# A change to a kernel

A Trainium2 kernel in Tile. Each change is traced through the code before it is run; then its result is given, and at the end why.

## The inputs

From the reference program:

~~~python
D_MODEL = 1024
BATCH = 1
SEQ = 256
DEPTH = 2
N_HEADS = 16
HEAD_DIM = D_MODEL // N_HEADS
N_KV_GROUPS = 4
HEADS_PER_GROUP = N_HEADS // N_KV_GROUPS
N_BRANCH = 3
CMP_LEN = 32
CMP_STRIDE = 16
CMP_HIDDEN = 4 * HEAD_DIM
SLC_LEN = 64
SLC_TOP_N = 16
WINDOW = 512
Q_BLOCK = 64
D_FF = 2816
CONV_WIDTH = 3
RMS_EPS = 1e-6
NEG_INF = -1e30
FORCE_SCORE = 1e30
GRID_W = 64
CTX_LEN = 256
N_MIXERS = 3
Q_BLOCK_2 = 128
ROPE_BASE = 10000.0
NORM_EPS = 1e-6
DIFF_DH = 64
DIFF_HEADS = D_MODEL // (2 * DIFF_DH)
GQA_DH = 128
GQA_HEADS = D_MODEL // GQA_DH
GQA_KV_HEADS = max(GQA_HEADS // 4, 1)
GQA_GROUP = GQA_HEADS // GQA_KV_HEADS
GLA_HEADS = 4
GLA_DK = D_MODEL // 2
GLA_DV = D_MODEL
GLA_DK_H = GLA_DK // GLA_HEADS
GLA_DV_H = GLA_DV // GLA_HEADS
GLA_GATE_RANK = 16
GLA_TAU = 16.0
GLA_CHUNK = 64
FFN_HIDDEN = ((8 * D_MODEL // 3 + 255) // 256) * 256
N_A = len(range(0, DEPTH, N_MIXERS))
N_B = len(range(1, DEPTH, N_MIXERS))
N_C = len(range(2, DEPTH, N_MIXERS))
def setup_inputs(seed=0):
    out = dict(first_inputs(seed))
    for name, value in second_inputs(seed + 1).items():
        if name != "x":
            out[name + "_2"] = value
    return out
def setup_inputs(seed=0):
    import zlib
    import numpy as np
    out = dict(_drawn_inputs(seed))
    spreads = {}
    factors = {'ada_b': 2.814,
     'kv_norm_g': 3.07,
     'kv_ada_b': 8.0,
     'cmp_pos': 3.199,
     'ada_b_2': 5.0,
     'norm1_g_2': 8.0,
     'norm2_g_2': 8.0,
     'diff_q_norm_2': 8.0,
     'diff_k_norm_2': 8.0,
     'diff_lambda_q1_2': 64.0,
     'diff_lambda_k1_2': 64.0,
     'diff_lambda_q2_2': 8.0,
     'diff_lambda_k2_2': 8.0,
     'diff_subln_2': 8.0,
     'gqa_q_norm_2': 8.0,
     'gqa_k_norm_2': 8.0}
    for name, (base, spread) in spreads.items():
        noise = np.random.default_rng([zlib.crc32(name.encode()), seed]).standard_normal(out[name].shape)
        drawn = base * np.exp(spread * noise) if base else spread * noise
        out[name] = jnp.asarray(drawn.astype(out[name].dtype))
    for name, factor in factors.items():
        out[name] = (out[name] * factor).astype(out[name].dtype)
    return out
~~~

## The kernel

This version passes the check below. Parts that the changes do not touch are left out, as marked.

~~~python
import math
from contextlib import ExitStack
import numpy as np
import concourse.bacc as bacc
import concourse.bass as bass
import concourse.tile as tile
from concourse import mybir
from concourse._compat import with_exitstack
from concourse.bass_utils import run_bass_kernel_spmd
from concourse.masks import make_identity
F32 = mybir.dt.float32
BF16 = mybir.dt.bfloat16
F32R = mybir.dt.float32r
AF = mybir.ActivationFunctionType
ALU = mybir.AluOpType
AX = mybir.AxisListType
PSUM = bass.MemoryType.PSUM
P = 128
D = 1024
KT = D // P
T = 256
TT = T // P
FF = 2816
NF = FF // P
EPS = 1e-6
LAMBDA_INIT = 0.8 - 0.6 * math.exp(0.0)
BIG = 1e30
NCMP = 15
COLS = {}
ROWS = {}
def _register(table, names):
    at = 0
    for name, width in names:
        table[name] = (at, width)
        at += width
    return at
NCOL = _register(COLS, [
    ("norm_g", 96), ("kv_norm", 8), ("norm1", 16), ("norm2", 16),
    ("conv", 24), ("ada_b", 144), ("kv_ada_b", 16), ("ada_b2", 96), ("subln", 1), ("pos", 32), ("valid", 2),
])
NROW = _register(ROWS, [
    ("dq", 64), ("dk", 64), ("gq", 128), ("gk", 128), ("lq1", 64), ("lk1", 64), ("lq2", 64), ("lk2", 64),
])
CFG = {"rate": 1.4, "early": 40, "bfill": (5.2, 0.1, 2.6), "kvfill": 5.0, "nsa_fill": 2.6, "diff_fill": 1.0, "diff_mid": 3.0, "rates": {},
       "ctx_at": 0, "order": "a002 a010 a011 b00 b01 a012 a020 a021 a022 k0 k1 a100 a101 a102 a110 a111 a112 "
                             "b02 b03 b04 b05 a120 a121 a122 b10 b11 b12 b13 b14 b15"}
class Slots:
    def __init__(self, src, width=None, n=None):
        if width is None:
            self.parts = src
        else:
            n = n or src.shape[1] // width
            self.parts = [src[:, k * width:(k + 1) * width] for k in range(n)]
        self.i = 0
    def next(self):
        self.i += 1
        return self.parts[(self.i - 1) % len(self.parts)]
class Kern:
    def __init__(self, tc, ctx, I, out, dbg):
        self.tc, self.nc, self.I, self.out, self.dbg = tc, tc.nc, I, out, dbg or {}
        pool = lambda name, bufs, **k: ctx.enter_context(tc.tile_pool(name=name, bufs=bufs, **k))
        self.cp = pool("consts", 1)
        self.rawp = pool("raw", 6)
        self.splitp = pool("split", 4)
        self.arena = pool("arena", 12)
# ... lines 66 to 83 left out
        self.nsa_fill = self.cfg["nsa_fill"]
        self.ahead = None
    def name(self, s):
        self.n += 1
        return f"{s}.{self.ph}.{self.n}"
    def ps(self, shape=(P, 512), tag="ps"):
        return self.psp.tile(list(shape), F32, tag=tag, bufs=6 if tag == "ps" else 2, name=self.name(tag))
    def chunk(self, dt=F32):
        return self.arena.tile([P, 2048], dt, tag="chunk", name=self.name("chunk"))
    def w(self, shape, tag, bufs=None, dt=F32):
        kw = {"bufs": bufs} if bufs else {}
        return self.wk.tile(list(shape), dt, tag=tag, name=self.name(tag), **kw)
    def col(self, name, i=0, n=None):
        at, width = COLS[name]
        n = width if n is None else n
        return self.cols[:, at + i:at + i + n]
    def row(self, name):
        at, width = ROWS[name]
        return self.rows[:, at:at + width]
    def setup(self):
        nc, I = self.nc, self.I
        self.cols = self.cp.tile([P, NCOL], F32, name="cols")
        self.x = self.cp.tile([P, TT, D], F32, name="x")
        self.xc = self.cp.tile([P, TT, D], F32, name="xc")
        nc.sync.dma_start(self.x, I["x"])
        self.srow(0)
        nc.sync.dma_start(self.cols, I["cols"])
        self.ident = self.cp.tile([P, P], F32, name="ident")
        make_identity(nc, self.ident)
        self.epsd = self.cp.tile([P, 1], F32, name="epsd")
        nc.vector.memset(self.epsd, D * EPS)
        self.nhalf = self.cp.tile([P, 16], F32, name="nhalf")
        nc.vector.memset(self.nhalf, -0.5)
    def tick(self, n=1):
        if self.started:
            self.credit += self.cfg["rates"].get(self.ph, self.cfg["rate"]) * n
        for _ in range(2):
            nxt = self.fetched[3] if self.fetched else self.queue[0][3] if self.queue else None
            if self.hold or nxt is None or self.credit < len(nxt):
                return
            self.credit -= len(nxt)
            self.step()
    def fetch(self):
        if not self.queue:
            return None
        src, j, key, conds, vs = self.queue.pop(0)
        return self.raw_half(src[j]), j, key, conds, vs
    def step(self):
        nc = self.nc
        raw, j, key, conds, vs = self.fetched or self.fetch()
        self.fetched = self.fetch()
        if not vs:
            vs.extend(self.cp.tile([P, KT], F32, name=self.name("vec")) for _ in conds)
        for (cond, bias), v in zip(conds, vs):
            junk = self.w([P, D], "vjunk", bufs=1, dt=BF16)
            nc.vector.scalar_tensor_tensor(junk, raw, 1.0, self.srow(cond), op0=ALU.mult, op1=ALU.mult,
                                           accum_out=v[:, j:j + 1])
        if j == KT - 1:
            for i, ((cond, bias), v) in enumerate(zip(conds, vs)):
                nc.vector.tensor_tensor(v, v, bias, op=ALU.add)
                self.vec[key, i] = v
            self.vec[key] = True
    def need(self, key):
        n = 0
        while key not in self.vec:
            assert self.fetched or self.queue, key
            self.step()
            n += 1
        if n:
            self.forced.append((self.ph, key, n))
        return self.vec[key]
    def peek(self):
        if self.ahead is None and self.filler is not None:
            self.advance()
        return self.ahead
    def advance(self):
        ph, self.ph = self.ph, "ctx"
        try:
            self.ahead = next(self.filler)
        except StopIteration:
            self.ahead = self.filler = None
        self.ph = ph
    def fd(self, us):
        while us > 0 and self.peek() is not None:
            us -= self.ahead[1]
            self.advance()
    def fa(self):
        if self.side is not None:
            try:
                next(self.side)
                return
            except StopIteration:
                self.side = None
        nxt = self.peek()
        if nxt is not None and (nxt[0] == "a" or nxt[0] == "p" and self.run_p):
            self.advance()
    def raw_half(self, src):
        t = self.rawp.tile([P, 1024], F32, tag="raw", name=self.name("raw"))
        wdt = 1
        for z in src.shape[1:]:
            wdt *= z
        dst = t[:, :wdt]
        if len(src.shape) == 3:
            dst = dst.rearrange("p (a b) -> p a b", a=src.shape[1])
        self.nc.sync.dma_start(dst, src)
        return t
    def raw_slab(self, src):
        return [self.raw_half(src[:, 0:1024]), self.raw_half(src[:, 1024:2048])]
    def split(self, src, width=1024):
        hi = self.splitp.tile([P, 1024], F32R, tag="whi", name=self.name("whi"))
        lo = self.splitp.tile([P, 1024], F32R, tag="wlo", name=self.name("wlo"))
        self.nc.scalar.copy(hi[:, :width], src)
        self.nc.vector.tensor_tensor(lo[:, :width], src, hi[:, :width].bitcast(F32), op=ALU.subtract)
        return hi, lo
    def slab(self, src):
        if not isinstance(src, tuple):
            src = (src[:, 0:1024], src[:, 1024:2048])
        with self.tc.high_priority(offset=self.early):
            out = [self.split(self.raw_half(z)) for z in src]
        self.tick()
        return out
    def gemv(self, src, key, conds):
        vs = []
        self.queue.extend((src, j, key, conds, vs) for j in range(KT))
    def first_ffn(self, g, win):
        nc, I = self.nc, self.I
        srow = self.srow(0)
        xn = self.chunk().rearrange("p (t d) -> p t d", t=TT)
        for t in range(TT):
            r = self.norm_r(self.x, t)
            nc.scalar.activation(xn[:, t], self.x[:, t], AF.Copy, scale=r)
        xT = self.chunk().rearrange("p (k t) -> p k t", k=KT)
        for q in range(4):
            ps = self.ps([P, 2, T])
            for k in range(2):
                for t in range(TT):
                    kt = 2 * q + k
                    nc.tensor.transpose(ps[:, k, t * P:(t + 1) * P], xn[:, t, kt * P:(kt + 1) * P], self.ident)
            nc.scalar.activation(xT[:, 2 * q:2 * q + 2], ps, AF.Copy, scale=math.sqrt(D))
        hi = self.chunk(F32R).rearrange("p (k t) -> p k t", k=KT)
        lo = self.chunk(F32R).rearrange("p (k t) -> p k t", k=KT)
        ab = self.cp.tile([P, KT, 2], F32, name=self.name("AB"))
        ws, pss = [], []
        def unit(s, k):
            ks = slice(k * P, (k + 1) * P)
            for half in range(2):
                whi, wlo = ws[s][half]
                out = pss[s][half]
                mm = nc.tensor.matmul
                mm(out, whi[:, ks], hi[:, k], start=(k == 0), stop=False)
                mm(out, whi[:, ks], lo[:, k], start=False, stop=False)
                mm(out, wlo[:, ks], hi[:, k], start=False, stop=(k == KT - 1))
        done = 0
        for item in "AAWAWAWAWAAA":
            if item == "W":
                s = len(ws)
                whi, wlo = self.chunk(F32R), self.chunk(F32R)
                for half in range(2):
                    c = slice(half * 1024, (half + 1) * 1024)
                    raw = self.raw_half(win[s][:, c])
                    nc.scalar.copy(whi[:, c], raw)
                    nc.vector.tensor_tensor(wlo[:, c], raw, whi[:, c].bitcast(F32), op=ALU.subtract)
                ws.append([(whi[:, h * 1024:(h + 1) * 1024], wlo[:, h * 1024:(h + 1) * 1024]) for h in range(2)])
                pss.append([self.ps([P, T], "ps" if s < 3 else "fps") for _ in range(2)])
                for k in range(done):
                    unit(s, k)
                continue
            k = done
            a, b = ab[:, k, 1:2], ab[:, k, 0:1]
            for v in range(2):
                raw = self.raw_half(I["ada_w"][v][k])
                junk = self.w([P, D], "vjunk", bufs=1, dt=BF16)
                nc.vector.scalar_tensor_tensor(junk, raw, 1.0, srow, op0=ALU.mult, op1=ALU.mult,
                                               accum_out=ab[:, k, v:v + 1])
            bb, ba = (self.col("ada_b", v * 8 + k, 1) for v in range(2))
            nc.vector.tensor_tensor(b, b, bb, op=ALU.add)
            nc.vector.tensor_scalar(a, a, ba, 1.0, op0=ALU.add, op1=ALU.add)
            nc.vector.tensor_tensor(a, a, g[:, k:k + 1], op=ALU.mult)
            tmp = self.w([P, T], "htmp", bufs=2)
            nc.vector.tensor_scalar(tmp, xT[:, k], a, b, op0=ALU.mult, op1=ALU.add)
            nc.scalar.copy(hi[:, k], tmp)
            nc.vector.tensor_tensor(lo[:, k], tmp, hi[:, k].bitcast(F32), op=ALU.subtract)
            done += 1
            for s in range(len(ws)):
                unit(s, k)
        hid = self.hid4()
        for s in range(4):
            self.swiglu(*pss[s], hid[s])
        self.hT = (hi, lo)
        return self.hT, hid
    def swiglu(self, gate, up, dst):
        nc = self.nc
        sg = self.w([P, T], "sg", bufs=2)
        nc.scalar.activation(sg, gate, AF.Silu)
        nc.vector.tensor_tensor(sg, sg, up, op=ALU.mult)
        self.put(dst, sg)
    def srow(self, cond):
        if cond not in self.srows:
            t = self.cp.tile([P, D], F32, name=f"srow{cond}")
            self.nc.sync.dma_start(t, self.I["crow"][cond:cond + 1, :].to_broadcast([P, D]))
            self.nc.scalar.activation(t, t, AF.Silu)
            self.srows[cond] = t
        return self.srows[cond]
    def ab(self, key_shift, key_scale, g, i=0):
        self.need(key_shift)
        self.need(key_scale)
        a = self.cp.tile([P, KT], F32, name=self.name("A"))
        self.nc.vector.scalar_tensor_tensor(a, self.vec[key_scale, i], 1.0, g, op0=ALU.add, op1=ALU.mult)
        return a, self.vec[key_shift, i]
    def grow(self, key, g=None, weight=1.0, i=0, tag="ps"):
        nc = self.nc
        self.need(key)
        v = self.vec[key, i]
        if g is not None:
            gc = self.w([P, KT], "gcol")
            nc.vector.scalar_tensor_tensor(gc, v, weight, g, op0=ALU.mult, op1=ALU.mult)
            v = gc
        ps = self.ps([KT, P], tag)
        nc.tensor.transpose(ps, v, self.ident)
        vt = self.w([P, P], "diag", bufs=4)[:KT]
        nc.scalar.copy(vt, ps)
        row = self.dram.tile([KT, P], F32, name=self.name("row"))
        nc.scalar.dma_start(row, vt)
        G = self.w([P, D], "G", bufs=2)
# ... lines 308 to 310 left out
    def rstd(self, ss, n, scale, eps_col=None, out=None):
        nc = self.nc
        v = self.w([P, n], "rv", bufs=4)
        if eps_col is None:
            nc.vector.tensor_scalar(v, ss, scale, EPS, op0=ALU.mult, op1=ALU.add)
        else:
            nc.vector.scalar_tensor_tensor(v, ss, scale, eps_col, op0=ALU.mult, op1=ALU.add)
        r = out if out is not None else self.w([P, n], "rr", bufs=4)
        nc.gpsimd.tensor_tensor(r, v, self.nhalf[:, 0:n], op=ALU.pow)
        return r
    def stats(self, x, t):
        nc = self.nc
        junk = self.w([P, 512], "junk", bufs=1, dt=BF16)
        ss = self.w([P, 2], "ss", bufs=4)
        for c in range(2):
            nc.scalar.activation(junk, x[:, t, c * 512:(c + 1) * 512], AF.Square, accum_out=ss[:, c:c + 1])
        return ss
    def rsum(self, ss):
        g = self.nc.gpsimd
        r = self.w([P, 1], "rr", bufs=4)
        v = self.w([P, 1], "rv", bufs=4)
        g.tensor_tensor(v, ss[:, 0:1], self.epsd, op=ALU.add)
        g.tensor_tensor(v, v, ss[:, 1:2], op=ALU.add)
        g.tensor_tensor(r, v, self.nhalf[:, 0:1], op=ALU.pow)
        return r
    def norm_r(self, x, t):
        return self.rsum(self.stats(x, t))
    def boundary(self, x, ab, post=None, f1=0.0, f2=0.0, f3=0.0):
        diags = []
        for t in range(TT):
            if post is not None:
                post(t)
            diags.append(self.norm_r(x, t))
        self.hold = True
        self.fd(f1)
        gen = self.norm_T(x, diags, ab, "ps")
        next(gen)
        self.fd(f2)
        for _ in gen:
# ... lines 350 to 352 left out
        return self.hT
    def norm_T(self, x, diags, ab, tag, step_kt=False):
        nc = self.nc
        hi = self.chunk(F32R).rearrange("p (k t) -> p k t", k=KT)
        lo = self.chunk(F32R).rearrange("p (k t) -> p k t", k=KT)
        step = 4 if tag == "ps" else 1
        rb = None
        for base in range(0, 4, step):
            pss = [self.ps(tag=tag) for _ in range(step)]
            ks = range(2 * base, 2 * (base + step))
            for t in range(TT):
                for kt in ks:
                    p = pss[kt // 2 - base]
                    o = (kt % 2) * T + t * P
                    nc.tensor.transpose(p[:, o:o + P], x[:, t, kt * P:(kt + 1) * P], self.ident)
            if rb is None:
                yield
                rp = self.ps([P, T], tag)
                for t in range(TT):
                    nc.tensor.matmul(rp[:, t * P:(t + 1) * P], diags[t].to_broadcast([P, P]), self.ident,
                                     start=True, stop=True)
                rb = self.w([P, T], "rb", bufs=1)
                nc.scalar.activation(rb, rp, AF.Copy, scale=math.sqrt(D))
                if callable(ab):
                    ab = ab()
                a, b = ab
            for kt in ks:
                if step_kt:
                    yield
                src = pss[kt // 2 - base][:, (kt % 2) * T:(kt % 2 + 1) * T]
                tmp = self.w([P, T], "htmp", bufs=2)
                nc.vector.scalar_tensor_tensor(tmp, src, a[:, kt:kt + 1], rb, op0=ALU.mult, op1=ALU.mult)
                nc.scalar.activation(hi[:, kt, :], tmp, AF.Identity, bias=b[:, kt:kt + 1])
                nc.vector.scalar_tensor_tensor(lo[:, kt, :], tmp, b[:, kt:kt + 1], hi[:, kt, :].bitcast(F32),
                                               op0=ALU.add, op1=ALU.subtract)
            if base + step < 4:
                yield
        self.hT = (hi, lo)
    def hid8(self):
        hi = self.chunk(F32R).rearrange("p (k t) -> p k t", k=8)
        lo = self.chunk(F32R).rearrange("p (k t) -> p k t", k=8)
        return [(hi[:, k, :], lo[:, k, :]) for k in range(8)]
    def hid4(self):
        c = self.chunk(F32R).rearrange("p (k t) -> p k t", k=8)
        return [(c[:, k, :], c[:, 4 + k, :]) for k in range(4)]
    def put(self, dst, src, scale=None):
        nc = self.nc
        hi, lo = dst
        if scale is None:
            nc.scalar.copy(hi, src)
            nc.vector.tensor_tensor(lo, src, hi.bitcast(F32), op=ALU.subtract)
        else:
            nc.scalar.activation(hi, src, AF.Copy, scale=scale)
            nc.vector.scalar_tensor_tensor(lo, src, scale, hi.bitcast(F32), op0=ALU.mult, op1=ALU.subtract)
    def mm3(self, out, shi, slo, mhi, mlo, first, last):
        mm = self.nc.tensor.matmul
        mm(out, shi, mhi, start=first, stop=False)
        mm(out, shi, mlo, start=False, stop=False)
        mm(out, slo, mhi, start=False, stop=last)
    def b_tile(self, ps, h, w):
        hhi, hlo = h
        whi, wlo = w
        for kt in range(KT):
            self.mm3(ps, whi[:, kt * P:(kt + 1) * P], wlo[:, kt * P:(kt + 1) * P], hhi[:, kt, :], hlo[:, kt, :],
                     kt == 0, kt == KT - 1)
    def a_step(self, acc, kx, w, first, last, t):
        mm = self.nc.tensor.matmul
        khi, klo = kx
        whi, wlo = w
        sl = slice(t * P, (t + 1) * P)
        for c in range(len(acc)):
            cs = slice(c * 512, (c + 1) * 512)
            mm(acc[c], khi[:, sl], whi[:, cs], start=first, stop=False)
            mm(acc[c], khi[:, sl], wlo[:, cs], start=False, stop=False)
        for c in range(len(acc)):
            cs = slice(c * 512, (c + 1) * 512)
            mm(acc[c], klo[:, sl], whi[:, cs], start=False, stop=last)
    def a_block(self, tiles, src, tag="ps", label=None):
        acc = [self.ps(tag=tag) for _ in range(TT)]
        for s in range(2):
            for half in range(2):
# ... lines 434 to 437 left out
                for k in range(2 * half, 2 * half + 2):
                    kt = 4 * s + k
                    ww = tuple(z[:, (k % 2) * 512:(k % 2 + 1) * 512] for z in w[half])
                    for t in range(TT):
                        self.a_step([acc[t]], tiles[kt], ww, kt == 0, kt == KT - 1, t)
        self.acc2 = acc
    def block(self, tiles, src):
        for _ in self.a_block(tiles, src):
            pass
        return self.acc2
    def proj_gen(self, tiles, src, pre, mid=None):
        pre()
        accs = [None, None]
        for s in range(2):
            for b in range(2):
                if s == 0:
                    accs[b] = [self.ps() for _ in range(TT)]
                elif b == 1 and mid is not None:
                    mid(accs[0])
                w = self.slab(src[2 * b + s])
                for half in range(2):
                    for k in range(2 * half, 2 * half + 2):
                        kt = 4 * s + k
                        ww = tuple(z[:, (k % 2) * 512:(k % 2 + 1) * 512] for z in w[half])
                        for t in range(TT):
                            self.a_step([accs[b][t]], tiles[kt], ww, kt == 0, kt == KT - 1, t)
                    yield
        self.acc4 = [[accs[0][t], accs[1][t]] for t in range(TT)]
    def proj(self, gen):
        for _ in gen:
            pass
        return self.acc4
    def ffn_in(self, h, src, dst, tag="ps", label=None):
        nc = self.nc
        if label is not None:
            yield label
        g, u = self.slab(src)
        ps = self.ps(tag=tag)
        self.b_tile(ps[:, 0:T], h, g)
        yield label
        self.b_tile(ps[:, T:2 * T], h, u)
        self.swiglu(ps[:, 0:T], ps[:, T:2 * T], dst)
    def ffn(self, h, win, wout, before_last, hid=None):
        acc = None
        ready = hid is not None
        if hid is None:
            hid = self.hid4()
        for j in range(0, NF, 4):
            n = min(4, NF - j)
            if j + n == NF:
                before_last()
            for k in range(0 if j == 0 and ready else n):
                for _ in self.ffn_in(h, win[j + k], hid[k]):
                    self.fa()
                self.fa()
            if acc is None:
                acc = [[self.ps() for _ in range(2)] for _ in range(TT)]
            last = j + n == NF
            if last:
                w = self.slab(wout[j // 2])
                for t in range(TT):
                    for k in range(n):
                        self.a_step(acc[t], hid[k], w[k], False, k == n - 1, t)
            else:
                for k in range(n):
                    if k % 2 == 0:
                        w = self.slab(wout[(j + k) // 2])
                    for t in range(TT):
                        self.a_step(acc[t], hid[k], w[k % 2], j + k == 0, False, t)
                    self.fa()
        return acc
    def post1(self, x, acc, G, t):
        nc = self.nc
        ss = self.w([P, 2], "ss", bufs=4)
        junk = self.w([P, 512], "junk", bufs=1, dt=BF16)
        for c in range(2):
            nc.scalar.activation(junk, acc[t][c], AF.Square, accum_out=ss[:, c:c + 1])
            nc.vector.tensor_tensor(acc[t][c], acc[t][c], G[:, c * 512:(c + 1) * 512], op=ALU.mult)
        r = self.rsum(ss)
        for c in range(2):
            xs = x[:, t, c * 512:(c + 1) * 512]
            nc.vector.scalar_tensor_tensor(xs, acc[t][c], r, xs, op0=ALU.mult, op1=ALU.add)
    def post2(self, x, src, G, t, cs):
        nc = self.nc
        for z, c in zip(src, cs):
            nc.vector.tensor_tensor(z, z, G[:, c * 512:(c + 1) * 512], op=ALU.mult)
        for z, c in zip(src, cs):
            xs = x[:, t, c * 512:(c + 1) * 512]
            nc.vector.tensor_tensor(xs, xs, z, op=ALU.add)
    def conv_mixer(self, h, before_last):
        nc, I = self.nc, self.I
# ... lines 529 to 532 left out
        for s in range(12):
            for half in self.slab(I["a_w_in"][s]):
                parts.append(half)
                if len(parts) < 3:
                    continue
# ... lines 538 to 546 left out
                y, z = sl.next(), sl.next()
                nc.vector.tensor_scalar(y, v, self.col("conv", 16 + j, 1), None, op0=ALU.mult)
                nc.vector.scalar_tensor_tensor(y[:, 1:], v[:, :T - 1], self.col("conv", 8 + j, 1), y[:, 1:],
                                               op0=ALU.mult, op1=ALU.add)
                nc.vector.scalar_tensor_tensor(y[:, 2:], v[:, :T - 2], self.col("conv", j, 1), y[:, 2:],
                                               op0=ALU.mult, op1=ALU.add)
                nc.vector.tensor_tensor(z, y, pb[:, 0:T], op=ALU.mult)
                self.put(hid[j], z)
# ... lines 555 to 557 left out
    def kv_proj(self, h):
        nc, I = self.nc, self.I
# ... lines 560 to 567 left out
        cts = Slots(r1[:, 1024:2048], T)
        nc.sync.dma_start(self.w2, I["cmp_w2"])
        k2 = self.chunk()
        self.kv2 = [k2[:, i * 1024:(i + 1) * 1024].rearrange("p (g t) -> p g t", g=4) for i in range(2)]
        for s in range(4):
            for half, w in enumerate(self.slab(I["kv_b"][s])):
# ... lines 574 to 584 left out
                nc.vector.tensor_copy(dst[64:128, 2 * gp + 1, 0:T - 1], ps[64:128, 1:T])
                nc.sync.dma_start(dst[64:128, 2 * gp, 0:T - 1], ct[0:64, 1:T])
                nc.sync.dma_start(dst[0:64, 2 * gp + 1, :], ct[64:128, :])
        acc = self.block(self.tiles_of(h), I["kv_v"])
        for t in range(TT):
            nc.scalar.copy(self.vn[:, t, :], acc[t])
    def kv_cmp(self):
        nc, I = self.nc, self.I
# ... lines 593 to 597 left out
        for i in range(2):
            for j in range(16):
                nc.scalar.activation(bt[:, j], self.kv2[i][:, :, 2 * j:2 * j + 16 * (NCMP - 1) + 1:16], AF.Identity,
                                     bias=self.col("pos", 16 * i + j, 1))
                if i == 1 and j % 4 == 3:
                    yield
            raws = self.raw_slab(I["cmp_w1"][2 * i]) + self.raw_slab(I["cmp_w1"][2 * i + 1])
            yield
            ps = self.ps([P, 2, n4])
            for m in range(2):
                for j in range(16):
                    o = (j % 4) * 256 + m * P
                    nc.tensor.matmul(ps[:, m, :], raws[j // 4][:, o:o + P], bt[:, j].rearrange("p g n -> p (g n)"),
                                     start=(j == 0), stop=(j == 15))
            tt = self.w([P, 512], "misc", bufs=1)
            t1 = tt[:, 0:2 * n4].rearrange("p (m n) -> p m n", m=2)
            t2 = tt[:, 256:256 + 2 * n4].rearrange("p (m n) -> p m n", m=2)
            nc.scalar.activation(t1, ps, AF.Square)
            nc.vector.tensor_scalar(t1, t1, 0.044715, 1.0, op0=ALU.mult, op1=ALU.add)
            nc.vector.tensor_tensor(t1, t1, ps, op=ALU.mult)
            nc.scalar.activation(t2, t1, AF.Tanh, scale=math.sqrt(2.0 / math.pi))
            nc.vector.scalar_tensor_tensor(t2, t2, 1.0, ps, op0=ALU.add, op1=ALU.mult)
            t2 = t2.rearrange("p m (g n) -> p m g n", g=4)
            yield
            yield
            if i == 0:
# ... lines 624 to 626 left out
                for par in range(2):
                    for gp in range(2):
                        for m in range(2):
                            nc.tensor.matmul(pk[64 * par:64 * par + 64, gp, :], self.w2[:, 0, m, :],
                                             hk[:, m, 2 * gp + par, :], start=(m == 0), stop=(m == 1))
                for par in range(2):
                    hs = slice(64 * par, 64 * par + 64)
                    nc.scalar.copy(self.kcT[hs, :, par, :], pk[hs])
            else:
                for rep in range(4):
                    nc.vector.tensor_scalar(pad[:, :, :, rep, 0:NCMP], t2, 0.5, None, op0=ALU.mult)
# ... lines 638 to 644 left out
        nc, I = self.nc, self.I
# ... lines 646 to 659 left out
        ps = self.ps([48, T])
        for kt in range(KT):
# ... lines 662 to 664 left out
        nc.scalar.activation(gt, ps, AF.Tanh, scale=0.5)
# ... lines 666 to 698 left out
        def cmp_T():
            for t, pc in enumerate(pcl):
                ps = self.ps([P, 4, P])
                for g in range(4):
                    par, gp = g % 2, g // 2
                    s0 = par * 8 + gp * 4
                    nc.tensor.transpose(ps[:, g, :], pc[:, s0:s0 + 4, :].rearrange("p a b -> p (a b)"), self.ident)
                nc.scalar.copy(pcT[:, :, t * P:(t + 1) * P], ps)
# ... lines 707 to 785 left out
        nc, I = self.nc, self.I
# ... lines 787 to 834 left out
    def tr_to(self, dst, src, nblk, tag="ps"):
        nc = self.nc
        ps = self.ps([P, nblk, P], tag)
        for j in range(nblk):
            nc.tensor.transpose(ps[:, j, :], src[:, j * P:(j + 1) * P], self.ident)
        nc.scalar.copy(dst, ps)
    def tiles_of(self, h):
        return [(h[0][:, kt, :], h[1][:, kt, :]) for kt in range(KT)]
# ... lines 843 to 857 left out
        def flush():
            for dst, o in pend:
                self.tr_to(dst, o, 4, tag)
        return flush
    def lam(self):
        nc = self.nc
        es = []
        for q, k in (("lq1", "lk1"), ("lq2", "lk2")):
            j = self.w([P, T], "htmp", bufs=2)[:, 0:64]
            s = self.cp.tile([P, 1], F32, name=self.name("ls"))
# ... lines 868 to 872 left out
        lam = self.cp.tile([P, 1], F32, name=self.name("lam"))
# ... lines 874 to 876 left out
        self.subl = self.cp.tile([P, 1], F32, name="subl")
# ... lines 878 to 931 left out
        def stage_d(h):
            ps = self.ps([P, T], tag)
            for t in range(TT):
                on, dg = state.pop(("o", h, t))
                nc.tensor.matmul(ps[:, t * P:(t + 1) * P], on, dg, start=True, stop=True)
            self.put(hid[h], ps, scale=self.subl)
# ... lines 938 to 950 left out
    def gqa_kv(self, tmp, outs, acc, keysT, vals, off, tabs, tag):
        nc = self.nc
        pend = []
        for t in range(TT):
            src = acc[t]
            nc.scalar.copy(vals[:, off // P + t, :], src[:, 256:512])
            o = self.head_norm(tmp, outs, src[:, 0:256], 2, 128, self.row("gk"), tabs[1] if tabs else None, t, None, True)
            pend.append((keysT[:, :, off + t * P:off + (t + 1) * P], o))
        def flush():
            for dst, o in pend:
                self.tr_to(dst, o, 2, tag)
        return flush
# ... lines 963 to 978 left out
        def stage_b(h, t):
            e, dg = state.pop((h, t))
            if t == 0:
                state["at", h] = ats.next().rearrange("p (k t) -> p k t", k=4)
            at = state["at", h]
            pt = self.ps([P, 4, P])
            for kb in range(4):
                nc.tensor.matmul(pt[:, kb, :], e[:, kb * P:(kb + 1) * P], dg, start=True, stop=True)
            nc.scalar.copy(at[:, :, t * P:(t + 1) * P], pt)
        def stage_c(h):
            at = state.pop(("at", h))
            o = self.ps([P, T])
            kvh = h // 4
            for kb in range(4):
                nc.tensor.matmul(o, vals[:, kb, kvh * P:(kvh + 1) * P], at[:, kb, :], start=(kb == 0), stop=(kb == 3))
            self.put(hid[h], o)
# ... lines 995 to 1003 left out
    def n1(self, l):
        return self.col("norm1", 8 * l, 8)
    def n2(self, l):
        return self.col("norm2", 8 * l, 8)
    def late_setup(self):
        nc, I = self.nc, self.I
        nc.sync.dma_start(self.xc, I["ctx"])
        self.rows = self.cp.tile([P, 384], F32, name="rows")
        nc.sync.dma_start(self.rows, I["rows"][:, 0:384].to_broadcast([P, 384]))
        self.lrows = self.w([P, 512], "misc", bufs=1)[:, 0:256]
        nc.sync.dma_start(self.lrows, I["rows"][:, 384:640].to_broadcast([P, 256]))
        self.lam()
    def ctx_stream(self):
        nc, I = self.nc, self.I
# ... lines 1018 to 1021 left out
        ab = self.ab(("b", 0, 0), ("b", 0, 1), self.n1(0), i=1)
        for _ in self.norm_T(self.xc, diags, ab, tag):
# ... lines 1024 to 1028 left out
        rq = self.cp.tile([P, TT, 16], F32, name="rqc")
# ... lines 1030 to 1046 left out
        self.kvd = self.dram.tile([2, P, 2048], F32, name="kvd")
# ... lines 1048 to 1050 left out
        G = self.grow(("b", 0, 2), i=1)
# ... lines 1052 to 1056 left out
        ab = self.ab(("b", 0, 3), ("b", 0, 4), self.n2(0), i=1)
        yield "d", 1.7
        G = self.grow(("b", 0, 5), i=1)
        for _ in self.norm_T(self.xc, diags, ab, tag):
# ... lines 1061 to 1091 left out
        ab = self.ab(("b", 1, 0), ("b", 1, 1), self.n1(1), i=1)
        for _ in self.norm_T(self.xc, diags, ab, tag):
# ... lines 1094 to 1100 left out
    def dump(self, key, ap):
        if key in self.dbg:
            self.nc.sync.dma_start(self.dbg[key], ap)
    def queue_vecs(self):
        I = self.I
        def a(l, s, v):
            i = l * 9 + s * 3 + v
            self.gemv(I["ada_w"][i], ("a", l, s, v), [(0, self.col("ada_b", i * 8, 8))])
        def b(l, v):
            bias = self.col("ada_b2", (l * 6 + v) * 8, 8)
            conds = [(1, bias), (2, bias)] if (l == 0 or v < 2) else [(1, bias)]
            self.gemv(I["ada_w2"][l * 6 + v], ("b", l, v), conds)
        def kv(q):
            self.gemv(I["kv_ada_w"][q], ("kv", q), [(0, self.col("kv_ada_b", 8 * q, 8))])
        for item in self.cfg["order"].split():
            {"a": a, "b": b, "k": kv}[item[0]](*[int(z) for z in item[1:]])
    def run(self):
        nc, I = self.nc, self.I
# ... lines 1119 to 1126 left out
        for n, (l, s) in enumerate(seq):
            self.ph = f"a{l}{s}"
            got = {}
            def before_last():
                if n == self.cfg["ctx_at"]:
                    self.filler = self.ctx_stream()
                    self.fd(2.5)
                got["G"] = self.grow(("a", l, s, 2), gpost(l, s), (0.5 if s != 1 else 1.0) * math.sqrt(D))
                if (l, s) == (0, 2):
                    got["ab"] = self.ab(("kv", 0), ("kv", 1), self.col("kv_norm"))
                    got["ab2"] = self.ab(("a", 1, 0, 0), ("a", 1, 0, 1), gpre(1, 0))
                elif n + 1 < len(seq):
                    l2, s2 = seq[n + 1]
                    got["ab"] = self.ab(("a", l2, s2, 0), ("a", l2, s2, 1), gpre(l2, s2))
                else:
                    got["ab"] = self.ab(("b", 0, 0), ("b", 0, 1), self.n1(0))
            if s == 1:
                acc = self.conv_mixer(h, before_last) if l == 0 else self.nsa(h, before_last)
            else:
                f = l * 2 + (s // 2)
                acc = self.ffn(h, I["ffn_w_in"][f * NF:(f + 1) * NF], I["ffn_w_out"][f * 11:(f + 1) * 11], before_last,
                               hid if n == 0 else None)
            h = self.boundary(self.x, got["ab"], lambda t: self.post1(self.x, acc, got["G"], t), *self.cfg["bfill"])
            self.dump(f"x_{l}_{s}", self.x)
            if (l, s) == (0, 2):
# ... lines 1152 to 1162 left out
    def second(self, h):
        nc, I = self.nc, self.I
# ... lines 1165 to 1169 left out
        rq = self.cp.tile([P, TT, 16], F32, name="rqx")
# ... lines 1171 to 1180 left out
        kc, vc = self.chunk(), self.chunk()
        nc.sync.dma_start(kc, self.kvd[0])
        nc.sync.dma_start(vc, self.kvd[1])
        kc, vc = kc.rearrange("p (h t) -> p h t", h=8), vc.rearrange("p (t d) -> p t d", t=TT)
        hid = self.hid8()
# ... lines 1186 to 1189 left out
        def post_at(t, *cs):
            self.post2(self.x, [got["acc"][t][c] for c in cs], got["G"], t, cs)
        def pre(key, l, gn, n_):
            def f():
                got["G"] = self.grow(key)
                got["ab"] = self.ab(("b", l, gn), ("b", l, gn + 1), n_)
            return f
        def mid(b0):
            for t in range(TT):
                self.post2(self.x, [b0[t]], got["G"], t, [0])
        pg = self.proj_gen(hid, I["diff_w_out"], pre(("b", 0, 2), 0, 3, self.n2(0)), mid)
        for n, _ in enumerate(self.diff_attend(es, ats, ons, qT, rq, [(kc, vc), (kT, vals)], "ps", hid)):
            if n in (45, 46):
                next(pg)
            else:
                self.fd(self.cfg["diff_fill"])
        got["acc"] = self.proj(pg)
        h = self.boundary(self.x, got["ab"], lambda t: post_at(t, 1), *self.cfg["bfill"])
        self.dump("y_0_0", self.x)
        self.ph = "bffn0"
        def before_last():
            got["G"] = self.grow(("b", 0, 5))
            got["ab"] = self.ab(("b", 1, 0), ("b", 1, 1), self.n1(1))
        def post(t):
            post_at(t, 0, 1)
        got["acc"] = self.ffn(h, I["ffn_w_in"][4 * NF:5 * NF], I["ffn_w_out"][44:55], before_last)
        h = self.boundary(self.x, got["ab"], post, 1e9)
        self.dump("y_0_1", self.x)
        self.ph = "gqa"
        tabs = self.rope_tables(Slots(self.chunk(), 512), "rope128", 128, ("gq", "gk"))
        qT = self.chunk().rearrange("p (h t) -> p h t", h=8)
        rq = self.cp.tile([P, TT, 8], F32, name="grq")
# ... lines 1222 to 1224 left out
        def gqa_q(c, acc):
            pend = []
            for t in range(TT):
                rr = rq[:, t, 4 * c:4 * c + 4]
                o = self.head_norm(tmp, outs, acc[t], 4, 128, self.row("gq"), tabs[0], t, rr, False)
                nc.vector.tensor_scalar(rr, rr, 128.0 ** -0.5, None, op0=ALU.mult)
                pend.append((qT[:, 4 * c:4 * c + 4, t * P:(t + 1) * P], o))
            def flush():
                for dst, o in pend:
                    self.tr_to(dst, o, 4)
            return flush
# ... lines 1236 to 1243 left out
        for n, _ in enumerate(self.gqa_attend(es, ats, qT, rq, self.gkT, self.gv, hid)):
# ... lines 1245 to 1250 left out
        got["acc"] = self.proj(pg)
        h = self.boundary(self.x, got["ab"], lambda t: post_at(t, 1))
        self.dump("y_1_0", self.x)
        self.ph = "bffn2"
        def before_last2():
            got["G"] = self.grow(("b", 1, 5))
        got["acc"] = self.ffn(h, I["ffn_w_in"][5 * NF:6 * NF], I["ffn_w_out"][55:66], before_last2)
        for t in range(TT):
            post(t)
            nc.sync.dma_start(self.out[:, t, :], self.x[:, t, :])
def host_layout(a):
    f = lambda z: np.ascontiguousarray(z)
    def amm(w):
        k, n = w.shape
        per = 2048 // n
        return w.reshape(k // (P * per), per, P, n).transpose(0, 2, 1, 3).reshape(-1, P, 2048)
    def ffin(w):
        return w.reshape(KT, P, 2, NF, P).transpose(3, 1, 2, 0, 4).reshape(NF, P, 2048)
    def btiles(w):
        t = w.reshape(KT, P, -1, P).transpose(2, 1, 0, 3).reshape(-1, P, 1024)
        return t.reshape(-1, 2, P, 1024).transpose(0, 2, 1, 3).reshape(-1, P, 2048)
    def blocks(w):
        return np.concatenate([amm(w[:, i:i + 512]) for i in range(0, w.shape[1], 512)])
    def vecs(w):
        return w.reshape(D, -1, KT, P).transpose(1, 2, 3, 0)
    def colv(v):
        v = v.reshape(-1, KT, P)
        return v.transpose(2, 0, 1).reshape(P, -1)
    o = {}
    toks = lambda x: f(x.reshape(TT, P, D).transpose(1, 0, 2))
    o["x"] = toks(a["x"])
    o["crow"] = f(np.stack([a["c"].reshape(D), a["c_2"].reshape(D), a["c_ctx_2"].reshape(D)]))
    o["ctx"] = toks(a["ctx_2"])
    o["ada_w"] = f(np.concatenate([vecs(a["ada_w"][l]) for l in range(2)]))
    o["kv_ada_w"] = f(vecs(a["kv_ada_w"]))
    o["ada_w2"] = f(np.concatenate([vecs(a["ada_w_2"][l]) for l in range(2)]))
    o["ffn_w_in"] = f(np.concatenate([ffin(a["ffn_w_in"][l, i]) for l in range(2) for i in range(2)] + [ffin(a["ffn_w_gu_2"][l]) for l in range(2)]))
    o["ffn_w_out"] = f(np.concatenate([amm(a["ffn_w_out"][l, i]) for l in range(2) for i in range(2)]
                                         + [amm(a["ffn_w_down_2"][l]) for l in range(2)]))
    dw = a["diff_w_in_2"][0]
    o["diff_w_in"] = f(blocks(dw))
    o["diff_w_out"] = f(blocks(a["diff_w_out_2"][0]))
    gw = a["gqa_w_in_2"][0]
    o["gqa_q"] = f(blocks(gw[:, :D]))
    o["gqa_kv"] = f(amm(gw[:, D:]))
    o["gqa_w_out"] = f(blocks(a["gqa_w_out_2"][0]))
    for dh in (64, 128):
        half = dh // 2
        inv = (np.float32(10000.0) ** (-np.arange(0, half, 2, dtype=np.float32) / np.float32(half))).astype(np.float32)
        pr, pc = np.arange(T) // 64, np.arange(T) % 64
        ang = [p.astype(np.float32)[:, None] * inv[None, :] for p in (pr, pc)]
        ang = np.concatenate([ang[0], ang[0], ang[1], ang[1]], axis=1)
        sign = np.tile(np.repeat(np.array([-1.0, 1.0], np.float32), dh // 4), 2)
        cs = np.stack([np.cos(ang), np.sin(ang) * sign]).astype(np.float32)
        o[f"rope{dh}"] = f(cs.reshape(2, TT, P, dh).transpose(2, 0, 1, 3))
    o["a_w_in"] = f(btiles(a["a_w_in"][0].reshape(D, 3, KT, P).transpose(0, 2, 1, 3).reshape(D, 3 * D)))
    o["a_w_out"] = f(blocks(a["a_w_out"][0]))
    kvw = a["kv_w"].reshape(D, 3, 2, 256)
    o["kv_b"] = f(btiles(np.concatenate([kvw[:, 0, 0], kvw[:, 0, 1], kvw[:, 1, 0], kvw[:, 2, 0]], axis=1)))
    o["kv_v"] = f(amm(np.concatenate([kvw[:, 1, 1], kvw[:, 2, 1]], axis=1)))
    o["cmp_w1"] = f(a["cmp_w1"].reshape(4, 8, P, 256).transpose(0, 2, 1, 3).reshape(4, P, 2048))
    o["cmp_w2"] = f(a["cmp_w2"].reshape(2, 2, P, 64).transpose(2, 0, 1, 3))
    bw = a["b_w_in"][0]
    qw = bw[:, :D].reshape(D, 2, 2, 4, 64).transpose(0, 1, 3, 2, 4).reshape(D, D)
    o["b_w_in"] = f(btiles(qw))
    o["b_gate"] = f(bw[:, D:].reshape(KT, P, 3, 2, 2, 4).transpose(1, 0, 2, 4, 3, 5).reshape(P, 384))
    o["b_w_out"] = f(blocks(a["b_w_out"][0].reshape(2, 2, 4, 64, D).transpose(0, 2, 1, 3, 4).reshape(D, D)))
    tq = np.arange(T).reshape(TT, P).T
    dd = tq[:, :, None] - np.arange(T)[None, None, :]
    o["dist"] = f(np.where(dd >= 0, dd, BIG).astype(np.float32))
    dc = tq[:, :, None] - (np.arange(NCMP) * 16 + 31)[None, None, :]
    dc = np.where(dc >= 0, dc, BIG).astype(np.float32)
    slopes = np.exp2(-8.0 * np.arange(1, 17, dtype=np.float32) / 16).astype(np.float32)
    slopes = slopes.reshape(2, 2, 4).transpose(1, 0, 2).reshape(2, 8)
    o["ctab"] = f(-(slopes[None, None, :, :, None] * dc[:, :, None, None, :]))
    pos = a["cmp_pos"].reshape(2, 16, P).transpose(2, 0, 1).reshape(P, 32)
    valid = np.ones((P, 2), np.float32)
    valid[:31, 0] = 0.0
    parts = {
        "norm_g": colv(a["norm_g"]),
        "kv_norm": colv(a["kv_norm_g"]), "norm1": colv(a["norm1_g_2"]), "norm2": colv(a["norm2_g_2"]),
        "conv": colv(a["a_conv"][0]), "ada_b": colv(a["ada_b"]), "kv_ada_b": colv(a["kv_ada_b"]),
        "ada_b2": colv(a["ada_b_2"]), "subln": a["diff_subln_2"].reshape(P, 1), "pos": pos, "valid": valid,
    }
    o["cols"] = f(np.concatenate([parts[n] for n in COLS], axis=1))
    rows = {
        "dq": a["diff_q_norm_2"], "dk": a["diff_k_norm_2"], "lq1": a["diff_lambda_q1_2"], "lk1": a["diff_lambda_k1_2"],
        "lq2": a["diff_lambda_q2_2"], "lk2": a["diff_lambda_k2_2"], "gq": a["gqa_q_norm_2"], "gk": a["gqa_k_norm_2"],
    }
    o["rows"] = f(np.concatenate([rows[n].reshape(1, -1) for n in ROWS], axis=1))
    return o
@with_exitstack
def body(ctx, tc, I, out, dbg=None, stop=None):
    k = Kern(tc, ctx, I, out, dbg)
    k.stop = stop
    k.run()
def kernel(**inputs):
    arrays = host_layout({k: np.asarray(v) for k, v in inputs.items()})
    nc = bacc.Bacc("TRN2", target_bir_lowering=False, num_devices=1)
    I = {k: nc.dram_tensor("in_" + k, v.shape, F32, kind="ExternalInput").ap() for k, v in arrays.items()}
    out = nc.dram_tensor("out", (P, TT, D), F32, kind="ExternalOutput").ap()
    with tile.TileContext(nc) as tc:
        body(tc, I, out)
    r = run_bass_kernel_spmd(nc, [{"in_" + k: v for k, v in arrays.items()}], core_ids=[0])
    got = r.results[0]["out"]
    return np.ascontiguousarray(got.transpose(1, 0, 2)).reshape(1, T, D)
~~~

## The check

Each version is built for the chip and then run in the instruction-level simulator with its race detector on. The run must end, and the outputs must be finite and agree with the reference within bounds. A version can fail by a data race, a semaphore race, a deadlock, NaN or inf, wrong values, a read of memory that it has not written, or a refusal by the build. The simulator fills memory that was never written with NaN and refuses most reads of bytes that still belong to an earlier tile. Tile gives a tile its slot at its first write; tiles of one tag take their slots in the order in which the code first writes them, while other ready work may be reordered; a deadlock over slots is found when the kernel is built. The race detector takes semaphore waits and drains, with what follows from them, as order. Queue order serves between TensorE's matmuls and transposes, except in the row-tile case below; on another engine it does not order a compute instruction's write after an earlier compute instruction's read, whatever the distance. It also counts as data races, when nothing orders them, two engines on one PSUM bank and 32-partition quadrant, reads included; two matmuls from different row tiles of one tiling mode into one bank and quadrant; and two Pool instructions in which different Q7 cores both read or both write the same 16 partitions, the cores being counted from each operand's start partition. A wait on an engine's compute instruction covers its earlier compute instructions. Most reads of SBUF or PSUM bytes last written under another tensor's name are refused, padding included.

## Change 1, to the kernel above

~~~diff
--- before.py
+++ after.py
@@ -35,7 +35,7 @@
         at += width
     return at
 NCOL = _register(COLS, [
-    ("norm_g", 96), ("kv_norm", 8), ("norm1", 16), ("norm2", 16),
+    ("c", 8), ("norm_g", 96), ("kv_norm", 8), ("norm1", 16), ("norm2", 16),
     ("conv", 24), ("ada_b", 144), ("kv_ada_b", 16), ("ada_b2", 96), ("subln", 1), ("pos", 32), ("valid", 2),
 ])
 NROW = _register(ROWS, [
@@ -105,9 +105,9 @@
         self.cols = self.cp.tile([P, NCOL], F32, name="cols")
         self.x = self.cp.tile([P, TT, D], F32, name="x")
         self.xc = self.cp.tile([P, TT, D], F32, name="xc")
-        nc.sync.dma_start(self.x, I["x"])
         self.srow(0)
         nc.sync.dma_start(self.cols, I["cols"])
+        nc.sync.dma_start(self.x, I["x"])
         self.ident = self.cp.tile([P, P], F32, name="ident")
         make_identity(nc, self.ident)
         self.epsd = self.cp.tile([P, 1], F32, name="epsd")
@@ -208,6 +208,8 @@
     def first_ffn(self, g, win):
         nc, I = self.nc, self.I
         srow = self.srow(0)
+        scol = self.cp.tile([P, KT], F32, name="scol")
+        nc.scalar.activation(scol, self.col("c"), AF.Silu)
         xn = self.chunk().rearrange("p (t d) -> p t d", t=TT)
         for t in range(TT):
             r = self.norm_r(self.x, t)
@@ -250,13 +252,16 @@
                 continue
             k = done
             a, b = ab[:, k, 1:2], ab[:, k, 0:1]
-            for v in range(2):
-                raw = self.raw_half(I["ada_w"][v][k])
-                junk = self.w([P, D], "vjunk", bufs=1, dt=BF16)
-                nc.vector.scalar_tensor_tensor(junk, raw, 1.0, srow, op0=ALU.mult, op1=ALU.mult,
-                                               accum_out=ab[:, k, v:v + 1])
+            raw = self.raw_half(I["ada_w"][0][k])
+            ps = self.ps([P, 1])
+            for kt in range(KT):
+                nc.tensor.matmul(ps, raw[:, kt * P:(kt + 1) * P], scol[:, kt:kt + 1], start=(kt == 0),
+                                 stop=(kt == KT - 1))
             bb, ba = (self.col("ada_b", v * 8 + k, 1) for v in range(2))
-            nc.vector.tensor_tensor(b, b, bb, op=ALU.add)
+            nc.vector.tensor_tensor(b, ps, bb, op=ALU.add)
+            raw = self.raw_half(I["ada_w"][1][k])
+            junk = self.w([P, D], "vjunk", bufs=1, dt=BF16)
+            nc.vector.scalar_tensor_tensor(junk, raw, 1.0, srow, op0=ALU.mult, op1=ALU.mult, accum_out=a)
             nc.vector.tensor_scalar(a, a, ba, 1.0, op0=ALU.add, op1=ALU.add)
             nc.vector.tensor_tensor(a, a, g[:, k:k + 1], op=ALU.mult)
             tmp = self.w([P, T], "htmp", bufs=2)
@@ -1282,6 +1287,7 @@
     o["crow"] = f(np.stack([a["c"].reshape(D), a["c_2"].reshape(D), a["c_ctx_2"].reshape(D)]))
     o["ctx"] = toks(a["ctx_2"])
     o["ada_w"] = f(np.concatenate([vecs(a["ada_w"][l]) for l in range(2)]))
+    o["ada_w"][0] = a["ada_w"][0][:, :D].reshape(KT, P, KT, P).transpose(2, 1, 0, 3).reshape(KT, P, D)
     o["kv_ada_w"] = f(vecs(a["kv_ada_w"]))
     o["ada_w2"] = f(np.concatenate([vecs(a["ada_w_2"][l]) for l in range(2)]))
     o["ffn_w_in"] = f(np.concatenate([ffin(a["ffn_w_in"][l, i]) for l in range(2) for i in range(2)] + [ffin(a["ffn_w_gu_2"][l]) for l in range(2)]))
@@ -1327,7 +1333,7 @@
     valid = np.ones((P, 2), np.float32)
     valid[:31, 0] = 0.0
     parts = {
-        "norm_g": colv(a["norm_g"]),
+        "c": colv(a["c"]), "norm_g": colv(a["norm_g"]),
         "kv_norm": colv(a["kv_norm_g"]), "norm1": colv(a["norm1_g_2"]), "norm2": colv(a["norm2_g_2"]),
         "conv": colv(a["a_conv"][0]), "ada_b": colv(a["ada_b"]), "kv_ada_b": colv(a["kv_ada_b"]),
         "ada_b2": colv(a["ada_b_2"]), "subln": a["diff_subln_2"].reshape(P, 1), "pos": pos, "valid": valid,
~~~

### Trace

1. The diff, hunk by hunk.
 - COLS gains ("c", 8) in front, so every later column offset moves by 8 and NCOL grows by 8.
 - setup: the DMA of `self.x` moves behind `srow(0)` and the DMA of `cols`, all on the sync queue.
 - first_ffn head: new constant tile `scol` [P, 8], written by a Silu ACTIVATE from `self.col("c")`.
 - first_ffn A item: the v=0 dot product on VectorE becomes 8 fp32 matmuls into a new `self.ps([P, 1])` of tag "ps". The add reads that PSUM tile and writes `b`. The v=1 product stays, with `accum_out=a`.
 - host_layout: `o["ada_w"][0]` is stored in another layout, and parts gains "c".

2. COLS. `_register` builds offsets in table order, `col` reads them from the table, and the host concatenates `for n in COLS`. The new part is `colv(a["c"])`: 1024 values to (1, 8, 128), transposed to (128, 1, 8), reshaped to (128, 8). The name and width 8 agree on both sides. NCOL sizes the tile, and 32 bytes per partition is small growth. This closes.

3. The moved DMA. Do any readers of `self.x` come before it in the code? `srow(0)` touches its own tile and `crow`; `make_identity` and the memsets touch other tiles. The first printed reader is `norm_r(self.x, t)` in first_ffn, which takes `self.x` as its operand. Tile derives the wait on the DMA from the access, so only the transfer order changes.

4. `scol`. It is written by `nc.scalar.activation(scol, self.col("c"), AF.Silu)`, whose source bytes come from the `cols` DMA issued in setup. All 8 columns are written before any matmul reads `scol[:, kt:kt + 1]`. ScalarE reading SBUF and writing SBUF in fp32 is legal. Silu is already used by `srow`.

5. Host layout. `vecs` gives (9, 8, 128, 1024) per layer, so `o["ada_w"][0]` has shape (8, 128, 1024). The new value is W[:, :1024] as (kin, pin, kout, pout), transposed (2, 1, 0, 3) to (kout, pin, kin, pout), then reshaped to (8, 128, 1024). `raw[:, kt * P:(kt + 1) * P]` is therefore [pin, pout] for input block kt, which is a proper stationary operand. With moving `scol[:, kt]` = silu(c) at kt*128+pin, the output partition is pout, summed over kt. That is the shift vector's block k. Does anyone else read index 0 in the old layout? The order string starts at a002, and a000 does not appear in it, so no queued `gemv` touches it. The array returned by `f(np.concatenate(...))` can be assigned into.

6. Operand legality of the matmul. lhsT is [128, 128] fp32 SBUF, rhs is [128, 1] fp32 SBUF, and out is [128, 1] fp32 PSUM. The group runs with start at kt=0 and stop at kt=7. Its bank is its own tile, since PSUM tiles are padded to one bank, so its start flag clears no other group's bits. VectorE reading `ps` with `bb` in SBUF has one PSUM input, which the Trainium skill's PSUM page allows.

7. The statistic `a`. It is `ab[:, k, 1:2]`, the same element as the former `ab[:, k, v:v + 1]` for v=1. `b` is column 0, now written by the add rather than updated in place. Both are written before `tmp` reads them.

8. PSUM slots. `ps()` passes `bufs=6 if tag == "ps" else 2`, so tag "ps" has six slots and "fps" two, together the 8 banks. Who holds "ps" slots while the A items run? The transposes for `xT` use four tiles, each evacuated by one ScalarE copy, and are gone once read.

9. Running "AAWAWAWAWAAA" by hand.
 - A0 and A1: one ps each, freed after the add. done = 2.
 - W, s=0: `pss.append([self.ps([P, T], "ps" ...) for _ in range(2)])`. unit(0,0) and unit(0,1) write both halves. Two slots are held.
 - A2: a third slot, freed after its add. unit(0,2). done = 3.
 - W, s=1: two more, first written in unit(1,0). Four held.
 - A3: a fifth slot, freed after its add. done = 4.
 - W, s=2: two more, first written in unit(2,0). Six held.
 - A4: `ps = self.ps([P, 1])`, first written by its matmul at kt=0. It needs a seventh slot of tag "ps".

10. Could one of the six be free by then? Each accumulator is open from `start=(k == 0)` to `stop=(k == KT - 1)` and is read afterwards in `self.swiglu(*pss[s], hid[s])`, after the loop. Its release depends on all accessors, the matmuls of k=4..7 and the swiglu reads included. unit(0, 4) reads `hi[:, 4]`, which is copied from `tmp`, computed with `b` of k=4, which is `tensor_tensor(b, ps, bb)` on the very tile waiting for a slot. The chain is: A4's tile waits for an accumulator's release, the release waits for unit(s, 4), and unit(s, 4) waits for A4's tile. It is a closed cycle.

11. Could reordering give A4 its slot before pss[2]? First writes of one tag occur in code order, and unit(2, 0) runs inside the W item with done = 4, ahead of A4. Even if A4 were served earlier, A5 to A7 would also ask for slots behind the six accumulators. The two "fps" slots go to s=3 and are another tag, so they cannot serve. The old code had no PSUM tile in an A item, so six plus two sufficed there exactly.

12. Remaining places. `raw` tiles: two per A item as before, tag "raw" with six slots; the first is freed after the matmuls and the second after the vector op. `vjunk` has one slot and one writer stream on VectorE, as Tile orders it. Neither adds a cycle before the one found.

13. Weighing. The host layout, columns, operands and bits all close. The finding of steps 9 and 10 does not depend on the schedule: the seventh request of tag "ps" at k=4 can never be met. A deadlock over slots is found at build, ahead of any numeric result. The forecast is a deadlock.

Verdict before the run: it deadlocks (chance of passing: 3 in 100).

### Result

The version deadlocked.

~~~text
DeadlockException: Deadlock detected!
Tile ps.a00.57_341 (needed by I-342, InstMatmult from kernel.py::258) is waiting for a slot of tag 'ps' of pool 'psum' (bufs=6); all of that tag's slots are held by ps.a00.32_197, ps.a00.33_198, ps.a00.43_249, ps.a00.44_250, ps.a00.54_313, ps.a00.55_314.
Tile fps.ctx.400_2256 (needed by I-2257, InstMatmult from kernel.py::372) is waiting for a slot of tag 'fps' of pool 'psum' (bufs=2); all of that tag's slots are held by fps.a00.65_389, fps.a00.66_390.
Tile raw.a00.115_679 (needed by I-680, InstDMACopy from kernel.py::188) is waiting for a slot of tag 'raw' of pool 'raw' (bufs=6); all of that tag's slots are held by raw.a00.109_667, raw.a00.112_673, raw.a00.56_339, raw.a00.67_421, raw.a00.72_467, raw.a00.77_513.
Tile whi.a00.110_669 (needed by I-671, InstTensorCopy from kernel.py::195) is waiting for a slot of tag 'whi' of pool 'split' (bufs=4); all of that tag's slots are held by whi.a00.102_629, whi.a00.105_635, whi.a00.92_586, whi.a00.95_592.
If the tiles on a line above must be live at the same time, raise bufs= for their tag or give some of them another tag.
  line 1358, in kernel: with tile.TileContext(nc) as tc:
~~~

## Trying a fix

Steps 9 and 10 found it: ps.a00.57_341 is A4's `self.ps([P, 1])`, and ps.a00.32_197 to ps.a00.55_314 are the six accumulators of s=0 to 2. The shifts must leave PSUM before the accumulators open; hoisting them keeps their matmuls and "AAWAWAWAWAAA".

~~~diff
--- before.py
+++ after.py
@@ -226,4 +226,11 @@
         lo = self.chunk(F32R).rearrange("p (k t) -> p k t", k=KT)
         ab = self.cp.tile([P, KT, 2], F32, name=self.name("AB"))
+        for k in range(KT):
+            raw = self.raw_half(I["ada_w"][0][k])
+            ps = self.ps([P, 1])
+            for kt in range(KT):
+                nc.tensor.matmul(ps, raw[:, kt * P:(kt + 1) * P], scol[:, kt:kt + 1], start=(kt == 0),
+                                 stop=(kt == KT - 1))
+            nc.vector.tensor_tensor(ab[:, k, 0:1], ps, self.col("ada_b", k, 1), op=ALU.add)
         ws, pss = [], []
         def unit(s, k):
@@ -253,11 +260,5 @@
             k = done
             a, b = ab[:, k, 1:2], ab[:, k, 0:1]
-            raw = self.raw_half(I["ada_w"][0][k])
-            ps = self.ps([P, 1])
-            for kt in range(KT):
-                nc.tensor.matmul(ps, raw[:, kt * P:(kt + 1) * P], scol[:, kt:kt + 1], start=(kt == 0),
-                                 stop=(kt == KT - 1))
-            bb, ba = (self.col("ada_b", v * 8 + k, 1) for v in range(2))
-            nc.vector.tensor_tensor(b, ps, bb, op=ALU.add)
+            ba = self.col("ada_b", 8 + k, 1)
             raw = self.raw_half(I["ada_w"][1][k])
             junk = self.w([P, D], "vjunk", bufs=1, dt=BF16)
~~~

Each shift tile is released by its own add, which needs no accumulator, so all eight pass through the six slots before s=0 opens. The item loop then holds six "ps" and two "fps" tiles, as before the change. The eight early `raw` tiles are released by their matmuls, so six slots suffice. What remains is a value fault hidden so far, in the `ada_w` layout or the one-column fp32 matmul; steps 5 and 6 argue against it. Chance of passing: 90 in 100.

The patched version passed the check.

The run confirms that the build orders the hoisted shifts and that the check accepts the values; the patched version was not run on a chip. The patch cures the fault and keeps the shift on TensorE. The cause says "The shifts must leave PSUM before the accumulators open", but those of k=0 to 3 found slots in step 9. Nor need all eight have left "before s=0 opens": a hoisted shift tile that still holds its slot then is freed by its own add, which waits for no accumulator. Given up is the spread of the shift weights' loads over the A items.

## Why change 1 failed

A tile that open accumulators depend on needs a slot which none of them holds. The rule comes from the message (every slot held) and the code's live ranges: a slot is freed after its tile's last use, and an accumulator's last use is in `swiglu`. Before the change the A items computed `b` in SBUF with `accum_out` and asked for no PSUM tile.

On a chip. The build stops while the instructions are being ordered, so no program exists and nothing reaches a chip.

The trace in hindsight. The forecast was right. Steps 9 and 10 decided it: the slot count of two, four and six held tiles recounts correctly, and the message lists six holders. Step 11's doubt, whether A4's tile could be served before the third pair, is settled by the message, which lists `ps.a00.54_313` and `ps.a00.55_314` as holders. Step 3 names only the first printed reader of `self.x`, since part of `run` is left out. The trace named no second fault, and the run showed none. The host layout, column offsets and `[P, 1]` matmul of steps 2, 5 and 6 stay in the patched version.

To carry over. When a change adds a tile inside a loop that already keeps tiles of the same tag open, count the tag's live tiles at each loop item against `bufs`, and check whether any remaining use of the open tiles depends on the new one.
